# A change to a kernel

A Trainium2 kernel in Tile. Each change is traced through the code before it is run; then its result is given, and at the end why.

## The inputs

From the reference program:

~~~python
D_MODEL = 1024
BATCH = 1
SEQ = 128
DEPTH = 2
DEC_BATCH = 1
DEC_SEQ = 256
PAST_LEN = 128
GRID_W = 64
N_HEADS = 8
QK_NOPE = 64
QK_ROPE = 32
V_HEAD = 64
KV_LORA = 256
Q_LORA = 384
MLA_W = N_HEADS * V_HEAD
LRU_W = 512
LRU_BLOCKS = 8
LRU_BD = LRU_W // LRU_BLOCKS
LRU_C = 8.0
CONV_W = 4
CONV_LEFT = 2
D_FF = 2816
IN_W = Q_LORA + KV_LORA + QK_ROPE + 2 * LRU_W
IN_SPLITS = (Q_LORA, Q_LORA + KV_LORA, Q_LORA + KV_LORA + QK_ROPE, Q_LORA + KV_LORA + QK_ROPE + LRU_W)
MIX_W = MLA_W + LRU_W
N_MOD = 9
ALPHA = (2.0 * DEPTH) ** 0.25
BETA = (8.0 * DEPTH) ** -0.25
ROPE_BASE = 10000.0
ATTN_SCALE = 1.0 / math.sqrt(QK_NOPE + QK_ROPE)
Q_BLOCK = 128
LN_EPS = 1e-5
RMS_EPS = 1e-6
kernel_name = "hybrid_mla_rglru_diffusion_step"
_drawn_inputs = setup_inputs
def setup_inputs(seed: int = 0) -> dict:
    key = jax.random.key(seed)
    ks = iter(jax.random.split(key, 32))
    f32 = jnp.float32
    def nrm(shape, s):
        return jax.random.normal(next(ks), shape, f32) * s
    lam_u = jax.random.uniform(next(ks), (DEPTH, 2, LRU_W), f32, 0.9, 0.999)
    return {
        "x_prompt": nrm((BATCH, SEQ, D_MODEL), 1.0),
        "x_sample": nrm((DEC_BATCH, DEC_SEQ, D_MODEL), 1.0),
        "cache_ckv": nrm((DEC_BATCH, DEPTH, PAST_LEN, KV_LORA), 1.0),
        "cache_krope": nrm((DEC_BATCH, DEPTH, PAST_LEN, QK_ROPE), 1.0),
        "state_lru": nrm((DEC_BATCH, DEPTH, 2, LRU_W), 0.5),
        "c": nrm((DEC_BATCH, D_MODEL), 1.0),
        "c_ctx": nrm((D_MODEL,), 1.0),
        "w_mod": nrm((DEPTH, D_MODEL, N_MOD * D_MODEL), 0.5 * D_MODEL ** -0.5),
        "b_mod": nrm((DEPTH, N_MOD * D_MODEL), 0.02),
        "ln_g": 1.0 + nrm((DEPTH, 3, D_MODEL), 0.02),
        "ln_b": nrm((DEPTH, 3, D_MODEL), 0.02),
        "w_ffn_up": nrm((DEPTH, 2, D_MODEL, 2 * D_FF), D_MODEL ** -0.5),
        "w_ffn_down": nrm((DEPTH, 2, D_FF, D_MODEL), BETA * D_FF ** -0.5),
        "w_in": nrm((DEPTH, D_MODEL, IN_W), D_MODEL ** -0.5),
        "q_norm_g": 1.0 + nrm((DEPTH, Q_LORA), 0.02),
        "kv_norm_g": 1.0 + nrm((DEPTH, KV_LORA), 0.02),
        "w_uq": nrm((DEPTH, Q_LORA, N_HEADS * (QK_NOPE + QK_ROPE)), Q_LORA ** -0.5),
        "w_ukv": nrm((DEPTH, KV_LORA, N_HEADS * (QK_NOPE + V_HEAD)), KV_LORA ** -0.5),
        "conv_w": nrm((DEPTH, CONV_W, LRU_W), CONV_W ** -0.5),
        "conv_b": nrm((DEPTH, LRU_W), 0.02),
        "lru_w_a": nrm((DEPTH, 2, LRU_BLOCKS, LRU_BD, LRU_BD), LRU_BD ** -0.5),
        "lru_b_a": nrm((DEPTH, 2, LRU_W), 0.1),
        "lru_w_x": nrm((DEPTH, 2, LRU_BLOCKS, LRU_BD, LRU_BD), LRU_BD ** -0.5),
        "lru_b_x": nrm((DEPTH, 2, LRU_W), 0.1),
        "lru_lambda": jnp.log(lam_u) - jnp.log1p(-lam_u),
        "w_o": nrm((DEPTH, MIX_W, D_MODEL), BETA * MIX_W ** -0.5),
    }
def setup_inputs(seed=0):
    import zlib
    import numpy as np
    out = dict(_drawn_inputs(seed))
    spreads = {}
    factors = {'cache_ckv': 8.0,
     'cache_krope': 8.0,
     'state_lru': 6.961,
     'q_norm_g': 8.0,
     'kv_norm_g': 2.802,
     'w_uq': 4.656,
     'lru_b_a': 2.804}
    for name, (base, spread) in spreads.items():
        noise = np.random.default_rng([zlib.crc32(name.encode()), seed]).standard_normal(out[name].shape)
        drawn = base * np.exp(spread * noise) if base else spread * noise
        out[name] = __import__('jax').numpy.asarray(drawn.astype(out[name].dtype))
    for name, factor in factors.items():
        out[name] = (out[name] * factor).astype(out[name].dtype)
    return out
~~~

## The kernel

This version passes the check below. Parts that the changes do not touch are left out, as marked.

~~~python
import math
from contextlib import ExitStack
import concourse.bass as bass
import concourse.tile as tile
from concourse import mybir
from concourse.masks import make_identity
from concourse._compat import with_exitstack
F32 = mybir.dt.float32
F32R = mybir.dt.float32r
AF = mybir.ActivationFunctionType
ALU = mybir.AluOpType
AX = mybir.AxisListType
PSUM = bass.MemoryType.PSUM
P = 128
D = 1024
KD = D // P
NC_TOK = 128
NL_TOK = 256
T = NC_TOK + NL_TOK
PAST = 128
DEPTH = 2
GRID_W = 64
H = 8
DN = 64
DR = 32
DV = 64
KV = 256
QL = 384
LW = 512
NLC = LW // P
LBD = 64
LRU_C = 8.0
CONV_W = 4
DFF = 2816
NF = DFF // P
O_CQ, O_KV, O_KR, O_UX, O_UG = 0, 384, 640, 672, 1184
N_MOD = 9
WM_AHEAD = 3
PIECE_AHEAD = 150
CHAIN_AHEAD = 200
ALPHA = (2.0 * DEPTH) ** 0.25
ATTN_SCALE = 1.0 / math.sqrt(DN + DR)
LN_EPS = 1e-5
RMS_EPS = 1e-6
ROPE_BASE = 10000.0
GELU_C = math.sqrt(2.0 / math.pi)
COND = ((0, NC_TOK), (NC_TOK, T))
@with_exitstack
def hybrid_step_kernel(ctx: ExitStack, tc: tile.TileContext, A):
    nc = tc.nc
    const = ctx.enter_context(tc.tile_pool(name="const", bufs=1))
    act = ctx.enter_context(tc.tile_pool(name="act", bufs=1))
    stage = ctx.enter_context(tc.tile_pool(name="stage", bufs=3))
    split_pool = ctx.enter_context(tc.tile_pool(name="split", bufs=3))
    wmp = ctx.enter_context(tc.tile_pool(name="wmp", bufs=3))
    tmp = ctx.enter_context(tc.tile_pool(name="tmp", bufs=2))
    ps_a = ctx.enter_context(tc.tile_pool(name="ps_a", bufs=4, space=PSUM))
    ps_g = ctx.enter_context(tc.tile_pool(name="ps_g", bufs=1, space=PSUM))
    ps_m = ctx.enter_context(tc.tile_pool(name="ps_m", bufs=3, space=PSUM))
    n_ps = [0]
    def acc_tile():
        n_ps[0] += 1
        return ps_a.tile([P, 512], F32, tag="acc", name=f"acc{n_ps[0]}")
    def misc_tile():
        n_ps[0] += 1
        return ps_m.tile([P, 512], F32, tag="ms", name=f"ms{n_ps[0]}")
    ident = const.tile([P, P], F32, name="ident")
    make_identity(nc, ident)
    ones32 = const.tile([P, 32], F32, name="ones32")
    nc.vector.memset(ones32, 1.0)
    mean_w = const.tile([P, P], F32, name="mean_w")
    nc.vector.memset(mean_w, 1.0 / D)
    mhalf = const.tile([P, 4], F32, name="mhalf")
    nc.vector.memset(mhalf, -0.5)
    def selector(name, entries, n):
        t = const.tile([P, n], F32, name=name)
        nc.vector.memset(t, 0.0)
        for row, col, v in entries:
            nc.vector.memset(t[row : row + 1, col : col + 1], v)
        return t
    sel_kv = selector("sel_kv", [(0, 0, 1 / KV), (32, 0, 1 / KV)], 1)
    sel_q = selector("sel_q", [(0, 0, 1 / QL), (32, 0, 1 / QL), (64, 0, 1 / QL)], 1)
    groups = [
        [("c", A["c"].rearrange("b (r p) -> (b r) p", p=P)),
         ("c_ctx", A["c_ctx"].rearrange("(r p) -> r p", p=P)),
         ("b_mod0", A["b_mod"][0].rearrange("(r p) -> r p", p=P)),
         ("conv_w", A["conv_w"].rearrange("l k (r p) -> (l k r) p", p=P))],
        [("b_mod1", A["b_mod"][1].rearrange("(r p) -> r p", p=P)),
# ... lines 89 to 98 left out
    vec = {}
    def load_small(gi):
        rows = sum(ap.shape[0] for _, ap in groups[gi])
        nat = tmp.tile([P, P], F32, tag="nat", name=f"nat{gi}")
        r = 0
        for _, ap in groups[gi]:
            nc.sync.dma_start(nat[r : r + ap.shape[0], :], ap)
            r += ap.shape[0]
        ps = misc_tile()
        nc.tensor.transpose(ps[:, :rows], nat[:rows, :], ident[:rows, :rows])
        t = const.tile([P, rows], F32, name=f"small{gi}")
# ... lines 110 to 115 left out
    sil = const.tile([P, KD, 32], F32, name="sil")
    nc.vector.memset(sil, 0.0)
    nc.scalar.activation(sil[:, :, 0:1], vec["c_ctx"].unsqueeze(2), AF.Silu)
    nc.scalar.activation(sil[:, :, 1:2], vec["c"].unsqueeze(2), AF.Silu)
    modv = [const.tile([P, N_MOD, KD, 2], F32, name=f"modv{l}") for l in range(DEPTH)]
    class Pump:
        def __init__(self, groups):
            self.steps = []
            for gi, (mods, c0, c1) in enumerate(groups):
                nk = 2 if len(mods) * (c1 - c0) <= KD else 1
                self.steps += [(gi, mods, c0, c1, k, nk) for k in range(0, KD, nk)]
            self.tiles, self.loaded, self.done = {}, 0, 0
        def load(self, ahead):
            while self.loaded < min(len(self.steps), self.done + ahead):
                gi, mods, c0, c1, k, nk = self.steps[self.loaded]
                wm = wmp.tile([P, 2 * D], F32, tag="wm", name=f"wm{gi}_{k}")
                w = (c1 - c0) * P
                joined = len(mods) > 1 and w == D and all(x == (mods[0][0], mods[0][1] + i) for i, x in enumerate(mods))
                parts = [(mods[0], len(mods) * w)] if joined else [(x, w) for x in mods]
                o = 0
                for (l, m), n in parts:
                    src = A["w_mod"][l, k * P : (k + nk) * P, m * D + c0 * P : m * D + c0 * P + n]
                    nc.sync.dma_start(wm[:, o : o + nk * n].rearrange("p (k c) -> p k c", k=nk),
                                      src.rearrange("(k p) c -> p k c", p=P))
                    o += nk * n
                self.tiles[self.loaded] = wm
                self.loaded += 1
        def step(self, n=1):
            for _ in range(n):
                self.load(1)
                gi, mods, c0, c1, k0, nk = self.steps[self.done]
                wm = self.tiles.pop(self.done)
                nm, ncc = len(mods), c1 - c0
                n = nm * ncc * 32
                if k0 == 0:
                    self.ps = ps_g.tile([P, 512], F32, tag="gm", name=f"gm{gi}")
                wv = wm[:, : nm * nk * ncc * P].rearrange("p (m k x g i) -> p k g m x i", m=nm, k=nk, x=ncc, g=4)
                for kk in range(nk):
                    k = k0 + kk
                    for g in range(4):
                        nc.tensor.matmul(self.ps[32 * g : 32 * g + 32, :n], sil[:, k, :], wv[:, kk, g],
                                         start=(k == 0), stop=(k == KD - 1))
                self.done += 1
                if k0 + nk == KD:
                    tt = tmp.tile([P, 16, 32], F32, tag="gmt", name=f"gmt{gi}", bufs=1)
                    nc.vector.transpose(tt.rearrange("p a b -> p (a b)")[:, :n], self.ps[:, :n])
                    for i, (l, m) in enumerate(mods):
                        nc.vector.tensor_tensor(
                            modv[l][:, m, c0:c1], tt[:, i * ncc : (i + 1) * ncc, 0:2],
                            vec[f"b_mod{l}"][:, m * KD + c0 : m * KD + c1].unsqueeze(2).to_broadcast([P, ncc, 2]), op=ALU.add)
    half = KD // 2
    pump = Pump([([(0, 0), (0, 1)], 0, half), ([(0, 0), (0, 1)], half, KD)]
                + [(g, 0, KD) for g in ([(0, 2), (0, 3)], [(0, 4), (0, 5)], [(0, 6), (0, 7)], [(0, 8), (1, 0)],
                                        [(1, 1), (1, 2)], [(1, 3), (1, 4)], [(1, 5), (1, 6)], [(1, 7)], [(1, 8)])])
    X = act.tile([P, KD, T], F32, name="X")
    def h_tiles(name):
        hh = act.tile([P, KD, T], F32R, tag="hh", name=f"hh_{name}")
        hl = act.tile([P, KD, T], F32R, tag="hl", name=f"hl_{name}")
        return hh, hl
    def load_x(pool):
        xn = []
        for i in range(T // P):
            xn.append(pool.tile([P, D], F32, name=f"xn{i}"))
            nc.sync.dma_start(xn[i], A["x_prompt"][0] if i == 0 else A["x_sample"][0, (i - 1) * P : i * P])
        for c in range(KD):
            ps = acc_tile()
            for i in range(T // P):
                nc.tensor.transpose(ps[:, i * P : (i + 1) * P], xn[i][:, c * P : (c + 1) * P], ident)
            nc.scalar.mul(X[:, c, :], ps[:, :T], ALPHA)
    def split_affine(hh, hl, c, G, B):
        h32 = tmp.tile([P, T], F32, tag="t1", bufs=3, name=f"h32_{n_ps[0]}_{c}")
        for r, (t0, t1) in enumerate(COND):
            nc.scalar.activation(hh[:, c, t0:t1], X[:, c, t0:t1], AF.Identity,
                                 bias=B[:, c, r : r + 1], scale=G[:, c, r : r + 1])
            if c % 2:
                nc.scalar.activation(h32[:, t0:t1], X[:, c, t0:t1], AF.Identity,
                                     bias=B[:, c, r : r + 1], scale=G[:, c, r : r + 1])
            else:
                nc.vector.tensor_scalar(h32[:, t0:t1], X[:, c, t0:t1], G[:, c, r : r + 1], B[:, c, r : r + 1],
                                        op0=ALU.mult, op1=ALU.add)
        nc.vector.tensor_tensor(hl[:, c, :], h32, hh[:, c, :].bitcast(F32), op=ALU.subtract)
    n_w = [0]
    def load_w(parts, turn=None):
        n_w[0] += 1
        ws = stage.tile([P, 2048], F32, tag="ws", name=f"ws{n_w[0]}")
        for view, src in parts:
            nc.sync.dma_start(view(ws), src)
        if turn is not None:
            turn(ws)
        return ws
    def load_rows(w, r0, nk, c0, ncol):
        def view(t):
            return t[:, : nk * ncol].rearrange("p (k c) -> p k c", c=ncol)
        return view(load_w([(view, w[r0 : r0 + nk * P, c0 : c0 + ncol].rearrange("(k p) c -> p k c", p=P))]))
    def piece(src):
        n_w[0] += 1
        _, a, b = src.shape
        parts = []
        for tag in ("wh", "wl"):
            t = split_pool.tile([P, 1024], F32R, tag=tag, name=f"{tag}{n_w[0]}")
            parts.append(t[:, : a * b].rearrange("p (a b) -> p a b", b=b))
        with tc.high_priority(offset=PIECE_AHEAD):
            nc.scalar.copy(parts[0], src)
            nc.vector.tensor_tensor(parts[1], src, parts[0].bitcast(F32), op=ALU.subtract)
        return parts
    def mm3(ps, wh, wl, xh, xl, start, stop):
        nc.tensor.matmul(ps, wh, xh, start=start, stop=False)
        nc.tensor.matmul(ps, wh, xl, start=False, stop=False)
        nc.tensor.matmul(ps, wl, xh, start=False, stop=stop)
    def product(ps, w, col, hh, hl, nk=KD):
        wh, wl = piece(w[:, :, col : col + P])
        for k in range(nk):
            mm3(ps, wh[:, k], wl[:, k], hh[:, k, :], hl[:, k, :], k == 0, k == nk - 1)
    def rstd_columns(ps, n, eps, name):
        v = tmp.tile([P, 4], F32, tag="v4", name=f"v_{name}")
        nc.vector.tensor_scalar(v[:, :n], ps, 1.0, eps, op0=ALU.mult, op1=ALU.add)
        r = tmp.tile([P, 4], F32, tag="r4", name=f"r_{name}")
        nc.gpsimd.tensor_tensor(r[:, :n], v[:, :n], mhalf[:, :n], op=ALU.pow)
        return r
    class Residual:
        def __init__(self, name, gate):
            self.name, self.gate = name, gate
            self.sums = [tmp.tile([P, T], F32, tag=f"sum{i}", name=f"sum{i}_{name}", bufs=1) for i in range(2)]
        def add(self, c, ps):
            last = c == KD - 1
            with tc.high_priority(offset=CHAIN_AHEAD) if last else ExitStack():
# ... lines 242 to 245 left out
                if c > 0:
                    sq = tmp.tile([P, T], F32, tag="sq", name=f"sq_{self.name}_{c}", bufs=3)
# ... lines 248 to 250 left out
            if not last:
                nc.gpsimd.tensor_tensor(self.sums[0], X[:, 0, :] if c == 1 else self.sums[0], X[:, c, :], op=ALU.add)
                nc.gpsimd.tensor_tensor(self.sums[1], self.sums[1], sq, op=ALU.add)
                if c == KD - 2:
                    pa = misc_tile()
                    for j in range(2):
                        self.columns(pa, j, self.sums[j])
                    self.part = tmp.tile([P, 3, 2], F32, tag="pa", name=f"pa_{self.name}", bufs=1)
                    nc.vector.tensor_copy(self.part, pa[:, :6].rearrange("p (a b) -> p a b", b=2))
            else:
                self.tail = (X[:, c, :], sq)
        def columns(self, pt, j, src):
            for i in range(T // P):
                nc.tensor.matmul(pt[:, 2 * i + j : 2 * i + j + 1], src[:, i * P : (i + 1) * P], mean_w[:, 0:1],
                                 start=True, stop=True)
        def moments(self, broadcast):
            name = self.name
            with tc.high_priority(offset=CHAIN_AHEAD):
                pt, pm = misc_tile(), None
                self.columns(pt, 0, self.tail[0])
                if broadcast:
                    pm = misc_tile()
                    nc.tensor.matmul(pm[:, :T], mean_w, self.sums[0], start=True, stop=False)
                    nc.tensor.matmul(pm[:, :T], mean_w, self.tail[0], start=False, stop=True)
                self.columns(pt, 1, self.tail[1])
                mv = tmp.tile([P, 3, 2], F32, tag="mv", name=f"mv_{name}")
                nc.vector.tensor_tensor(mv, pt[:, :6].rearrange("p (a b) -> p a b", b=2), self.part, op=ALU.add)
                m2 = tmp.tile([P, 4], F32, tag="m2", name=f"m2_{name}")
                nc.vector.tensor_tensor(m2[:, :3], mv[:, :, 0], mv[:, :, 0], op=ALU.mult)
                nc.vector.scalar_tensor_tensor(m2[:, :3], mv[:, :, 1], LN_EPS, m2[:, :3], op0=ALU.add, op1=ALU.subtract)
                rs = tmp.tile([P, 4], F32, tag="r4", name=f"r_{name}")
                nc.gpsimd.tensor_tensor(rs[:, :3], m2[:, :3], mhalf[:, :3], op=ALU.pow)
            return pm, mv, rs
        def normalise(self):
            pm, _, rs = self.moments(True)
            pr = misc_tile()
            for i in range(3):
                nc.tensor.matmul(pr[:, i * P : (i + 1) * P], rs[:, i : i + 1].to_broadcast([P, P]), ident, start=True, stop=True)
            for c in range(KD):
                nc.vector.tensor_tensor(X[:, c, :], X[:, c, :], pm[:, :T], op=ALU.subtract)
                nc.vector.tensor_tensor(X[:, c, :], X[:, c, :], pr[:, :T], op=ALU.mult)
                yield c
    class LastResidual(Residual):
        def __init__(self, name, gate):
            super().__init__(name, gate)
            t = [wmp.tile([P, 2 * D], F32, tag="wm", name=f"last{i}") for i in range(3)]
            self.rows = [t[0][:, :D], t[0][:, D:], t[1][:, :D]]
            self.g, self.b = t[2][:, :D], t[2][:, D:]
            l = DEPTH - 1
            nc.sync.dma_start(self.g, A["ln_g"][l, 2].partition_broadcast(P))
            nc.sync.dma_start(self.b, A["ln_b"][l, 2].partition_broadcast(P))
        def add(self, c, ps):
            super().add(c, ps)
            pt = misc_tile()
            for i in range(3):
                nc.tensor.transpose(pt[:, i * P : (i + 1) * P], X[:, c, i * P : (i + 1) * P], ident)
            for i in range(3):
                (nc.vector.tensor_copy if i == 2 else nc.scalar.copy)(self.rows[i][:, c * P : (c + 1) * P], pt[:, i * P : (i + 1) * P])
        def finish(self, dsts):
            _, mv, rs = self.moments(False)
            for i, dst in enumerate(dsts):
                r = self.rows[i]
                for h in range(2):
                    s = slice(h * D // 2, (h + 1) * D // 2)
                    nc.vector.scalar_tensor_tensor(r[:, s], r[:, s], mv[:, i, 0:1], self.g[:, s], op0=ALU.subtract, op1=ALU.mult)
                    nc.vector.scalar_tensor_tensor(r[:, s], r[:, s], rs[:, i : i + 1], self.b[:, s], op0=ALU.mult, op1=ALU.add)
                    nc.sync.dma_start(dst[:, s], r[:, s])
    def boundary_vectors(l, s, nl, nm):
        g = vec["ln_g"][:, (3 * l + s) * KD : (3 * l + s + 1) * KD]
        b = vec["ln_b"][:, (3 * l + s) * KD : (3 * l + s + 1) * KD]
        gb, bb = (x.unsqueeze(2).to_broadcast([P, KD, 2]) for x in (g, b))
        G = tmp.tile([P, KD, 2], F32, tag="G", name=f"G{l}{s}")
        B = tmp.tile([P, KD, 2], F32, tag="B", name=f"B{l}{s}")
        ag = tmp.tile([P, 2, KD], F32, tag="ag", name=f"ag{l}{s}")
        nc.vector.scalar_tensor_tensor(G, modv[nl][:, nm + 1], 1.0, gb, op0=ALU.add, op1=ALU.mult)
        nc.vector.scalar_tensor_tensor(B, modv[nl][:, nm + 1], 1.0, bb, op0=ALU.add, op1=ALU.mult)
        nc.vector.tensor_tensor(B, B, modv[nl][:, nm], op=ALU.add)
        nc.vector.tensor_scalar_mul(ag[:, 0], g, ALPHA)
        nc.vector.tensor_scalar_mul(ag[:, 1], b, ALPHA)
        return G, B, ag
    def next_input(res, l, s, nl, nm, steps):
        G, B, ag = boundary_vectors(l, s, nl, nm)
        hh, hl = h_tiles(f"{nl}{nm}")
        pump.step(steps)
        for c in res.normalise():
            split_affine(hh, hl, c, G, B)
        for c in range(KD):
            nc.gpsimd.tensor_scalar(X[:, c, :], X[:, c, :], ag[:, 0, c : c + 1], ag[:, 1, c : c + 1],
                                    op0=ALU.mult, op1=ALU.add)
        return hh, hl
    def ffn(l, s, hh, hl, up_steps, down_steps, first=None, residual=Residual):
        wu, wd = A["w_ffn_up"][l, s], A["w_ffn_down"][l, s]
        with tc.tile_pool(name=f"ffn{l}{s}", bufs=1) as fp:
            gh = fp.tile([P, NF, T], F32R, name=f"gh{l}{s}")
            gl = fp.tile([P, NF, T], F32R, name=f"gl{l}{s}")
            for j in range(NF // 2):
                if j == 0 and first is not None:
                    wg, wx = first
                else:
                    wg, wx = (load_rows(wu, 0, KD, o + 2 * P * j, 2 * P) for o in (0, DFF))
                for i in range(2):
                    f = 2 * j + i
                    pg, px = acc_tile(), acc_tile()
                    product(pg[:, :T], wg, i * P, hh, hl)
                    product(px[:, :T], wx, i * P, hh, hl)
                    a = tmp.tile([P, T], F32, tag="t1", bufs=3, name=f"a{l}{s}_{f}")
                    nc.scalar.activation(a, pg[:, :T], AF.Silu)
                    nc.vector.tensor_tensor(a, a, px[:, :T], op=ALU.mult)
                    nc.scalar.copy(gh[:, f, :], a)
                    nc.vector.tensor_tensor(gl[:, f, :], a, gh[:, f, :].bitcast(F32), op=ALU.subtract)
                    if f >= 4 and up_steps:
                        pump.load(WM_AHEAD)
                        pump.step()
                        up_steps -= 1
            m = 2 if s == 0 else 8
            gate = tmp.tile([P, KD, 2], F32, tag="gate", name=f"gate{l}{s}")
            nc.vector.tensor_scalar_mul(gate, modv[l][:, m], 0.5)
            res = residual(f"f{l}{s}", gate)
            for j in range(KD // 2):
                pp = [acc_tile(), acc_tile()]
                for f0, nf in ((0, 8), (8, 8), (16, 6)):
                    w = load_rows(wd, f0 * P, nf, 2 * P * j, 2 * P)
                    if down_steps:
                        pump.load(WM_AHEAD)
                        pump.step()
                        down_steps -= 1
                    for i in range(2):
                        wh, wl = piece(w[:, :, i * P : (i + 1) * P])
                        for f in range(nf):
                            mm3(pp[i][:, :T], wh[:, f], wl[:, f],
                                gh[:, f0 + f, :], gl[:, f0 + f, :], f0 + f == 0, f0 + f == NF - 1)
                for i in range(2):
                    res.add(2 * j + i, pp[i])
        return res
    def token_scale(sq_chunks, sel, eps, name):
        st = misc_tile()
        n = len(sq_chunks)
        for g, sq in enumerate(sq_chunks):
            nc.tensor.matmul(st[32 * g : 32 * g + 32, :T], ones32, sq, start=True, stop=True)
        sb = tmp.tile([P, T], F32, tag="st", name=f"st_{name}", bufs=1)
        nc.vector.tensor_copy(sb[: 32 * n], st[: 32 * n, :T])
        pt = misc_tile()
        for i in range(3):
            nc.tensor.matmul(pt[:, i : i + 1], sb[: 32 * n, i * P : (i + 1) * P], sel[: 32 * n], start=True, stop=True)
        rs = rstd_columns(pt[:, :3], 3, eps, name)
        pr = misc_tile()
# ... lines 397 to 399 left out
    def mixer(l, hh, hl, steps):
        w_in = A["w_in"][l]
        with ExitStack() as es:
            def pool(name, **kw):
                return tc.tile_pool(name=f"{name}{l}", bufs=1, reuse_waits="tile", **kw)
            mp = es.enter_context(pool("mix"))
            kr = mp.tile([P, 512], F32, name=f"kr{l}")
            rr = mp.tile([P, T], F32, name=f"rr{l}")
            ckh = mp.tile([P, 2, 512], F32R, name=f"ckh{l}")
            ckl = mp.tile([P, 2, 512], F32R, name=f"ckl{l}")
            cqh = mp.tile([P, 3, T], F32R, name=f"cqh{l}")
            cql = mp.tile([P, 3, T], F32R, name=f"cql{l}")
            us = [mp.tile([P, T], F32, name=f"uc{l}{c}") for c in range(NLC)]
# ... lines 413 to 415 left out
            ckv = lp.tile([P, 2, 512], F32, name=f"ckv{l}")
# ... lines 417 to 424 left out
            nat = tmp.tile([P, KV], F32, tag="sq", bufs=3, name=f"cn{l}")
            nc.sync.dma_start(nat, A["cache_ckv"][0, l])
            natr = tmp.tile([P, DR], F32, tag="sq", bufs=3, name=f"crn{l}")
# ... lines 428 to 436 left out
            for j in range(2):
# ... lines 438 to 441 left out
                sq = tmp.tile([P, T], F32, tag="sq", name=f"sqkv{l}{j}", bufs=3)
# ... lines 443 to 457 left out
            ob = tmp.tile([P, KV], F32, tag="sq", name=f"ob{l}", bufs=3)
            nc.scalar.copy(ob, ps[:, :KV])
            nc.sync.dma_start(A["o_ckv"][0, l], ob)
            def turn(ws):
                v = ws[:, : KD * P].rearrange("p (k c) -> p k c", c=P)
                nc.gpsimd.tensor_copy(v[:, :, 96:112], v[:, :, 80:96])
                nc.gpsimd.tensor_copy(v[:, :, 112:128], v[:, :, 64:80])
# ... lines 465 to 469 left out
            krm = tmp.tile([P, T], F32, tag="t1", bufs=3, name=f"krm{l}")
# ... lines 471 to 477 left out
            ob = tmp.tile([P, DR], F32, tag="obr", name=f"obr{l}", bufs=1)
# ... lines 479 to 482 left out
            for j in range(3):
# ... lines 484 to 488 left out
                sq = tmp.tile([P, T], F32, tag="sq", name=f"sqq{l}{j}", bufs=3)
                nc.scalar.activation(sq, ps[:, :T], AF.Square)
                sqs.append(sq)
                h32 = tmp.tile([P, T], F32, tag="t1", bufs=3, name=f"cq32{l}{j}")
# ... lines 493 to 499 left out
            def gate_branch(c):
                if c % 2 == 0:
                    w_g[0] = load_rows(w_in, 0, KD, O_UG + c * P, 2 * P)
                ps = acc_tile()
                product(ps[:, :T], w_g[0], (c % 2) * P, hh, hl)
                s2 = tmp.tile([P, T], F32, tag="t1", bufs=3, name=f"gu{l}{c}")
                nc.scalar.activation(s2, ps[:, :T], AF.Square, scale=math.sqrt(0.044715))
                nc.vector.scalar_tensor_tensor(s2, s2, 1.0, ps[:, :T], op0=ALU.add, op1=ALU.mult)
                nc.scalar.activation(s2, s2, AF.Tanh, scale=GELU_C)
                nc.vector.scalar_tensor_tensor(s2, s2, 1.0, ps[:, :T], op0=ALU.add, op1=ALU.mult)
                nc.vector.scalar_tensor_tensor(us[c], us[c], 0.5, s2, op0=ALU.mult, op1=ALU.mult)
# ... lines 511 to 514 left out
            vt = qkv.tile([P, 4, H * DV], F32, name=f"vt{l}")
# ... lines 516 to 523 left out
            def turn_q(ws):
                v = ws[:, :1536].rearrange("p (x e) -> p x e", e=P)
                nc.gpsimd.tensor_copy(v[:, :, 96:112], v[:, :, 80:96])
                nc.gpsimd.tensor_copy(v[:, :, 112:128], v[:, :, 64:80])
            def keys(hf):
                kT[hf] = qkv.tile([P, 4, 512], F32, tag="kT", name=f"kT{l}{hf}")
                wh, wl = piece(w_kv[:, :, 0, 256 * hf : 256 * hf + 256])
                for j in range(2):
                    ps = acc_tile()
                    for k in range(2):
                        mm3(ps, wh[:, k, j * P : (j + 1) * P], wl[:, k, j * P : (j + 1) * P], ckh[:, k, :], ckl[:, k, :], k == 0, k == 1)
                    nc.vector.tensor_copy(kT[hf][0:64, 2 * j, :], ps[0:64])
                    nc.scalar.copy(kT[hf][0:64, 2 * j + 1, :], ps[64:128])
                for h in range(4):
                    nc.sync.dma_start(kT[hf][64:96, h, :], kr[64:96, :])
            def values():
                wh, wl = piece(w_kv[:, :, 1, :])
                for t in range(4):
                    ps = acc_tile()
                    for k in range(2):
                        mm3(ps, ckh[:, k, t * P : (t + 1) * P], ckl[:, k, t * P : (t + 1) * P], wh[:, k], wl[:, k], k == 0, k == 1)
                    (nc.scalar.copy if t % 2 else nc.vector.tensor_copy)(vt[:, t, :], ps)
            def queries(hf):
                qT[hf] = qkv.tile([P, 4, T], F32, tag="qT", name=f"qT{l}{hf}")
# ... lines 548 to 550 left out
                for j in range(4):
# ... lines 552 to 557 left out
                    t2 = tmp.tile([P, T], F32, tag="t1", bufs=3, name=f"qr2{l}{hf}{j}")
# ... lines 559 to 575 left out
            for hp in range(H // 2):
# ... lines 577 to 580 left out
                ops = ps_m.tile([P, 512], F32, tag="ms", name=f"pv{l}{hp}")
                pTs = []
                for e in range(2):
# ... lines 584 to 587 left out
                    mx = tmp.tile([P, 4], F32, tag="mx", name=f"mx{l}{h}")
# ... lines 589 to 592 left out
                    pr_ = sp.tile([P, 896], F32, tag="p", name=f"p{l}{h}", bufs=2)
                    sm = tmp.tile([P, 4], F32, tag="sm", name=f"sm{l}{h}")
# ... lines 595 to 601 left out
                    pT = sp.tile([P, 896], F32, tag="pT", name=f"pT{l}{h}", bufs=2)
# ... lines 603 to 624 left out
                nc.vector.tensor_tensor(ml[:, hp, :], ops[:, :T], mh[:, hp, :].bitcast(F32), op=ALU.subtract)
            pump.step(steps)
            res = Residual(f"m{l}", modv[l][:, 5])
            for j in range(KD // 2):
# ... lines 629 to 637 left out
    def conv(l, c, u, ps):
        def wk(k):
            i = (l * CONV_W + k) * NLC + c
            return vec["conv_w"][:, i : i + 1]
        nc.scalar.activation(u, ps[:, :T], AF.Identity, bias=vec["conv_b"][:, l * NLC + c : l * NLC + c + 1], scale=wk(2))
        for k in (0, 1, 3):
            s = k - 2
            for t0, t1 in COND:
                o0, o1 = max(t0, t0 - s), min(t1, t1 - s)
                nc.vector.scalar_tensor_tensor(u[:, o0:o1], ps[:, o0 + s : o1 + s], wk(k), u[:, o0:o1],
                                               op0=ALU.mult, op1=ALU.add)
    def load_gates(l):
# ... lines 650 to 657 left out
        ws = stage.tile([P, 2048], F32, tag="ws", name=f"wsg{l}")
        nc.gpsimd.memset(ws, 0.0)
        for view, src in ws_parts:
            nc.sync.dma_start(view(ws), src)
        return ws.rearrange("p (y c m) -> p y c m", y=4, c=NLC)
    def lru_steps(l, lp, gw, us):
        st = {}
        def gates(c):
            uh = lp.tile([P, T], F32R, tag="uch", name=f"uch{l}{c}")
            ul = lp.tile([P, T], F32R, tag="ucl", name=f"ucl{l}{c}")
# ... lines 668 to 670 left out
            tr, ti = (lp.tile([P, 2, T], F32, tag=n, name=f"{n}{l}{c}", bufs=2) for n in ("tr", "ti"))
# ... lines 672 to 678 left out
        def decay(c):
            tr, ti = st[c]
            av, s = (lp.tile([P, 2, T], F32, tag=n, name=f"{n}{l}{c}", bufs=b) for n, b in (("av", 1), ("s", 1)))
            for d in range(2):
                ix = (l * 2 + d) * NLC + c
                k = half_l[:, ix : ix + 1]
                nc.scalar.activation(av[:, d], tr[:, d], AF.Exp, bias=k, scale=k)
                nc.scalar.activation(tr[:, d], tr[:, d], AF.Tanh, bias=k, scale=k)
                nc.vector.scalar_tensor_tensor(ti[:, d], ti[:, d], 1.0, us[c], op0=ALU.add, op1=ALU.mult)
            nc.scalar.activation(s, av, AF.Square)
            nc.vector.scalar_tensor_tensor(tr, s, 1.0, tr, op0=ALU.add, op1=ALU.mult)
            st[c].append(av)
        def scan(c):
            tr, ti, av = st[c]
            nc.vector.tensor_tensor(ti, tr, ti, op=ALU.mult)
            for d in range(2):
                ix = (l * 2 + d) * NLC + c
                for t0, t1, init in ((0, P, 0.0), (P, T, vec["state"][:, ix : ix + 1])):
                    sl = slice(t0, t1) if d == 0 else slice(t1 - 1, t0 - 1 if t0 else None, -1)
                    nc.vector.tensor_tensor_scan(tr[:, d, sl], av[:, d, sl], ti[:, d, sl], init, op0=ALU.mult, op1=ALU.add)
                e = P - 1 if d == 0 else 0
                nc.scalar.copy(stf[:, ix : ix + 1], tr[:, d, e : e + 1])
            nc.vector.tensor_tensor(us[c], tr[:, 0], tr[:, 1], op=ALU.add)
# ... lines 702 to 717 left out
    G0 = const.tile([P, KD, 2], F32, name="G0")
    hh, hl = h_tiles("in")
    with tc.tile_pool(name="init", bufs=1, side="right", reuse_waits="tile") as ip:
        pump.load(3)
        load_x(ip)
    first = [load_rows(A["w_ffn_up"][0, 0], 0, KD, o, 2 * P) for o in (0, DFF)]
# ... lines 724 to 731 left out
    tab = const.tile([P, T], F32, name="tab")
    nc.sync.dma_start(tab, A["tab"])
    stf = const.tile([P, DEPTH * 2 * NLC], F32, name="stf")
    hb = const.tile([P, 2, 16], F32, name="hb")
    nc.vector.tensor_scalar_mul(hb[:, 0], vec["b_a"], 0.5)
    nc.vector.tensor_scalar_mul(hb[:, 1], vec["b_x"], 0.5)
    half_l = const.tile([P, 16], F32, name="half_l")
    lam = vec["lam"]
    sp_t = [const.tile([P, 16], F32, name=f"spt{i}") for i in range(4)]
# ... lines 741 to 756 left out
    for l in range(DEPTH):
        res = ffn(l, 0, hh, hl, *((8, 8) if l == 0 else (4, 0)), first=first if l == 0 else None)
        hh, hl = next_input(res, l, 0, l, 3, 4 if l == 0 else 2)
        res = mixer(l, hh, hl, 4 if l == 0 else 6 + 4)
        hh, hl = next_input(res, l, 1, l, 6, 4)
        last = l + 1 == DEPTH
        res = ffn(l, 1, hh, hl, *((0, 0) if last else (4, 8)), residual=LastResidual if last else Residual)
        if not last:
            hh, hl = next_input(res, l, 2, l + 1, 0, 4)
    res.finish([A["o_prompt"][0], A["o_sample"][0, :P], A["o_sample"][0, P:]])
    ps = misc_tile()
    nc.tensor.transpose(ps[:16, :P], stf, ident)
    so = tmp.tile([P, P], F32, tag="nat", name="so")
    nc.vector.tensor_copy(so[:16], ps[:16, :P])
    nc.sync.dma_start(A["o_state"].rearrange("b l d (r p) -> (b l d r) p", p=P), so[:16])
_INS = ["x_prompt", "x_sample", "cache_ckv", "cache_krope", "state_lru", "c", "c_ctx", "w_mod", "b_mod", "ln_g", "ln_b",
        "w_ffn_up", "w_ffn_down", "w_in", "q_norm_g", "kv_norm_g", "w_uq", "w_ukv", "conv_w", "conv_b", "lru_w_a",
        "lru_b_a", "lru_w_x", "lru_b_x", "lru_lambda", "w_o"]
_OUTS = [("o_prompt", (1, 128, 1024)), ("o_sample", (1, 256, 1024)), ("o_ckv", (1, 2, 128, 256)),
         ("o_krope", (1, 2, 128, 32)), ("o_state", (1, 2, 2, 512))]
def _constants():
# ... lines 778 to 784 left out
    tab[64:96, NC_TOK:] = np.tile(np.cos(ang).astype(np.float32).T, (2, 1))
# ... lines 786 to 789 left out
def kernel(**inputs):
# ... lines 791 to 797 left out
    data = {n: _np.ascontiguousarray(inputs[n]) for n in _INS}
    data.update(_constants())
    for name, a in data.items():
        arrays[f"in_{name}_dram"] = a
        aps[name] = nc.dram_tensor(f"in_{name}_dram", a.shape, _mybir.dt.from_np(a.dtype), kind="ExternalInput").ap()
    for name, shape in _OUTS:
        aps[name] = nc.dram_tensor(f"{name}_dram", shape, F32, kind="ExternalOutput").ap()
# ... lines 805 to 809 left out
~~~

## The check

Each version is built for the chip and then run in the instruction-level simulator with its race detector on. The run must end, and the outputs must be finite and agree with the reference within bounds. A version can fail by a data race, a semaphore race, a deadlock, NaN or inf, wrong values, a read of memory that it has not written, or a refusal by the build. The simulator fills memory that was never written with NaN and refuses most reads of bytes that still belong to an earlier tile. Tile gives a tile its slot at its first write; tiles of one tag take their slots in the order in which the code first writes them, while other ready work may be reordered; a deadlock over slots is found when the kernel is built.

## Change 1, to the kernel above

~~~diff
--- before.py
+++ after.py
@@ -45,6 +45,16 @@
 ROPE_BASE = 10000.0
 GELU_C = math.sqrt(2.0 / math.pi)
 COND = ((0, NC_TOK), (NC_TOK, T))
+H2 = KD // 2
+def by_vector(*mods):
+    return [([x], c, c + H2, True) for x in mods for c in (0, H2)]
+def by_tensor(*mods):
+    return [(list(mods), 0, KD, False)]
+PUMPED = (by_vector((0, 2), (0, 3), (0, 4), (0, 5)) + by_tensor((0, 6), (0, 7)) + by_tensor((0, 8), (1, 0))
+          + by_vector((1, 1), (1, 3), (1, 4)) + by_tensor((1, 2)) + by_tensor((1, 5), (1, 6)) + by_tensor((1, 7), (1, 8)))
+PLAN = ((range(4, 16), range(0, 4)), (range(2, 14), ()), (range(2, 2), ()), ((), ()))
+NEXT_STEPS = (3, 3, 3, 3, 3)
+MIX_STEPS = (10, 10)
 @with_exitstack
 def hybrid_step_kernel(ctx: ExitStack, tc: tile.TileContext, A):
     nc = tc.nc
@@ -70,6 +80,8 @@
     nc.vector.memset(ones32, 1.0)
     mean_w = const.tile([P, P], F32, name="mean_w")
     nc.vector.memset(mean_w, 1.0 / D)
+    zeros = const.tile([P, 6], F32, name="zeros")
+    nc.vector.memset(zeros, 0.0)
     mhalf = const.tile([P, 4], F32, name="mhalf")
     nc.vector.memset(mhalf, -0.5)
     def selector(name, entries, n):
@@ -117,17 +129,21 @@
     nc.vector.memset(sil, 0.0)
     nc.scalar.activation(sil[:, :, 0:1], vec["c_ctx"].unsqueeze(2), AF.Silu)
     nc.scalar.activation(sil[:, :, 1:2], vec["c"].unsqueeze(2), AF.Silu)
+    rows = const.tile([P, 2, 32], F32, name="rows")
+    nc.vector.memset(rows, 0.0)
+    for r in range(2):
+        nc.vector.memset(rows[:, r, r : r + 1], 1.0)
     modv = [const.tile([P, N_MOD, KD, 2], F32, name=f"modv{l}") for l in range(DEPTH)]
     class Pump:
         def __init__(self, groups):
             self.steps = []
-            for gi, (mods, c0, c1) in enumerate(groups):
-                nk = 2 if len(mods) * (c1 - c0) <= KD else 1
-                self.steps += [(gi, mods, c0, c1, k, nk) for k in range(0, KD, nk)]
-            self.tiles, self.loaded, self.done = {}, 0, 0
+            for gi, (mods, c0, c1, vector) in enumerate(groups):
+                nk = 2 * KD // (len(mods) * (c1 - c0))
+                self.steps += [(gi, mods, c0, c1, k, nk, vector) for k in range(0, KD, nk)]
+            self.tiles, self.loaded, self.done, self.ready = {}, 0, 0, None
         def load(self, ahead):
             while self.loaded < min(len(self.steps), self.done + ahead):
-                gi, mods, c0, c1, k, nk = self.steps[self.loaded]
+                gi, mods, c0, c1, k, nk, _ = self.steps[self.loaded]
                 wm = wmp.tile([P, 2 * D], F32, tag="wm", name=f"wm{gi}_{k}")
                 w = (c1 - c0) * P
                 joined = len(mods) > 1 and w == D and all(x == (mods[0][0], mods[0][1] + i) for i, x in enumerate(mods))
@@ -142,31 +158,58 @@
                 self.loaded += 1
         def step(self, n=1):
             for _ in range(n):
+                self.finish()
                 self.load(1)
-                gi, mods, c0, c1, k0, nk = self.steps[self.done]
+                gi, mods, c0, c1, k0, nk, vector = self.steps[self.done]
                 wm = self.tiles.pop(self.done)
                 nm, ncc = len(mods), c1 - c0
-                n = nm * ncc * 32
+                w = nm * ncc * P
                 if k0 == 0:
-                    self.ps = ps_g.tile([P, 512], F32, tag="gm", name=f"gm{gi}")
-                wv = wm[:, : nm * nk * ncc * P].rearrange("p (m k x g i) -> p k g m x i", m=nm, k=nk, x=ncc, g=4)
-                for kk in range(nk):
-                    k = k0 + kk
-                    for g in range(4):
-                        nc.tensor.matmul(self.ps[32 * g : 32 * g + 32, :n], sil[:, k, :], wv[:, kk, g],
-                                         start=(k == 0), stop=(k == KD - 1))
+                    self.ps, self.fresh, self.sum = ps_g.tile([P, 512], F32, tag="gm", name=f"gm{gi}"), True, None
+                if vector:
+                    self.add_vector(gi, wm[:, : nk * w].rearrange("p (k c) -> p k c", k=nk), k0)
+                else:
+                    wv = wm[:, : nk * w].rearrange("p (m k c) -> p k m c", m=nm, k=nk)
+                    for kk in range(nk):
+                        self.add_tensor(sil[:, k0 + kk, :], wv[:, kk].rearrange("p m (x g i) -> p g m x i", g=4, i=32),
+                                        self.sum is None and k0 + kk == KD - 1)
                 self.done += 1
                 if k0 + nk == KD:
-                    tt = tmp.tile([P, 16, 32], F32, tag="gmt", name=f"gmt{gi}", bufs=1)
-                    nc.vector.transpose(tt.rearrange("p a b -> p (a b)")[:, :n], self.ps[:, :n])
-                    for i, (l, m) in enumerate(mods):
-                        nc.vector.tensor_tensor(
-                            modv[l][:, m, c0:c1], tt[:, i * ncc : (i + 1) * ncc, 0:2],
-                            vec[f"b_mod{l}"][:, m * KD + c0 : m * KD + c1].unsqueeze(2).to_broadcast([P, ncc, 2]), op=ALU.add)
+                    self.ready = (gi, mods, c0, c1)
+                    if not vector:
+                        self.finish()
+        def finish(self):
+            if self.ready is None:
+                return
+            gi, mods, c0, c1 = self.ready
+            nm, ncc, self.ready = len(mods), c1 - c0, None
+            if self.sum is not None:
+                for r in range(2):
+                    self.add_tensor(rows[:, r], self.sum[:, r].rearrange("p (m x g i) -> p g m x i", m=nm, g=4, i=32), r == 1)
+            for i, (l, m) in enumerate(mods):
+                tt = tmp.tile([P, ncc, 32], F32, tag="gmt", name=f"gmt{gi}{i}", bufs=1)
+                nc.vector.transpose(tt.rearrange("p a b -> p (a b)"), self.ps[:, i * ncc * 32 : (i + 1) * ncc * 32])
+                nc.vector.tensor_tensor(
+                    modv[l][:, m, c0:c1], tt[:, :, 0:2],
+                    vec[f"b_mod{l}"][:, m * KD + c0 : m * KD + c1].unsqueeze(2).to_broadcast([P, ncc, 2]), op=ALU.add)
+        def add_tensor(self, lhsT, wv, stop):
+            n = wv.shape[2] * wv.shape[3] * 32
+            for g in range(4):
+                nc.tensor.matmul(self.ps[32 * g : 32 * g + 32, :n], lhsT, wv[:, g], start=self.fresh, stop=stop)
+            self.fresh = False
+        def add_vector(self, gi, wv, k0):
+            first = self.sum is None
+            if first:
+                self.sum = tmp.tile([P, 2, wv.shape[2]], F32, tag="gsum", name=f"gsum{gi}", bufs=1)
+            for kk in range(wv.shape[1]):
+                for r in range(2):
+                    s = sil[:, k0 + kk, r : r + 1]
+                    if first and kk == 0:
+                        nc.vector.tensor_scalar_mul(self.sum[:, r], wv[:, kk], s)
+                    else:
+                        nc.vector.scalar_tensor_tensor(self.sum[:, r], wv[:, kk], s, self.sum[:, r], op0=ALU.mult, op1=ALU.add)
     half = KD // 2
-    pump = Pump([([(0, 0), (0, 1)], 0, half), ([(0, 0), (0, 1)], half, KD)]
-                + [(g, 0, KD) for g in ([(0, 2), (0, 3)], [(0, 4), (0, 5)], [(0, 6), (0, 7)], [(0, 8), (1, 0)],
-                                        [(1, 1), (1, 2)], [(1, 3), (1, 4)], [(1, 5), (1, 6)], [(1, 7)], [(1, 8)])])
+    pump = Pump([([(0, 0), (0, 1)], c, c + half, False) for c in (0, half)] + PUMPED)
     X = act.tile([P, KD, T], F32, name="X")
     def h_tiles(name):
         hh = act.tile([P, KD, T], F32R, tag="hh", name=f"hh_{name}")
@@ -233,6 +276,7 @@
         nc.gpsimd.tensor_tensor(r[:, :n], v[:, :n], mhalf[:, :n], op=ALU.pow)
         return r
     class Residual:
+        broadcast = True
         def __init__(self, name, gate):
             self.name, self.gate = name, gate
             self.sums = [tmp.tile([P, T], F32, tag=f"sum{i}", name=f"sum{i}_{name}", bufs=1) for i in range(2)]
@@ -252,38 +296,36 @@
                 nc.gpsimd.tensor_tensor(self.sums[0], X[:, 0, :] if c == 1 else self.sums[0], X[:, c, :], op=ALU.add)
                 nc.gpsimd.tensor_tensor(self.sums[1], self.sums[1], sq, op=ALU.add)
                 if c == KD - 2:
-                    pa = misc_tile()
+                    self.pt = misc_tile()
+                    nc.tensor.matmul(self.pt[:, :6], mean_w, zeros, start=True, stop=False)
                     for j in range(2):
-                        self.columns(pa, j, self.sums[j])
-                    self.part = tmp.tile([P, 3, 2], F32, tag="pa", name=f"pa_{self.name}", bufs=1)
-                    nc.vector.tensor_copy(self.part, pa[:, :6].rearrange("p (a b) -> p a b", b=2))
+                        self.columns(j, self.sums[j])
+                    if self.broadcast:
+                        self.pm = misc_tile()
+                        nc.tensor.matmul(self.pm[:, :T], mean_w, self.sums[0], start=True, stop=False)
             else:
                 self.tail = (X[:, c, :], sq)
-        def columns(self, pt, j, src):
+        def columns(self, j, src, stop=False):
             for i in range(T // P):
-                nc.tensor.matmul(pt[:, 2 * i + j : 2 * i + j + 1], src[:, i * P : (i + 1) * P], mean_w[:, 0:1],
-                                 start=True, stop=True)
-        def moments(self, broadcast):
+                nc.tensor.matmul(self.pt[:, 2 * i + j : 2 * i + j + 1], src[:, i * P : (i + 1) * P], mean_w[:, 0:1],
+                                 start=False, stop=stop and i == T // P - 1)
+        def moments(self):
             name = self.name
             with tc.high_priority(offset=CHAIN_AHEAD):
-                pt, pm = misc_tile(), None
-                self.columns(pt, 0, self.tail[0])
-                if broadcast:
-                    pm = misc_tile()
-                    nc.tensor.matmul(pm[:, :T], mean_w, self.sums[0], start=True, stop=False)
-                    nc.tensor.matmul(pm[:, :T], mean_w, self.tail[0], start=False, stop=True)
-                self.columns(pt, 1, self.tail[1])
-                mv = tmp.tile([P, 3, 2], F32, tag="mv", name=f"mv_{name}")
-                nc.vector.tensor_tensor(mv, pt[:, :6].rearrange("p (a b) -> p a b", b=2), self.part, op=ALU.add)
+                self.columns(0, self.tail[0])
+                self.columns(1, self.tail[1], stop=True)
+                if self.broadcast:
+                    nc.tensor.matmul(self.pm[:, :T], mean_w, self.tail[0], start=False, stop=True)
+                mv = self.pt[:, :6].rearrange("p (a b) -> p a b", b=2)
                 m2 = tmp.tile([P, 4], F32, tag="m2", name=f"m2_{name}")
-                nc.vector.tensor_tensor(m2[:, :3], mv[:, :, 0], mv[:, :, 0], op=ALU.mult)
+                nc.scalar.activation(m2[:, :3], mv[:, :, 0], AF.Square)
                 nc.vector.scalar_tensor_tensor(m2[:, :3], mv[:, :, 1], LN_EPS, m2[:, :3], op0=ALU.add, op1=ALU.subtract)
                 rs = tmp.tile([P, 4], F32, tag="r4", name=f"r_{name}")
                 nc.gpsimd.tensor_tensor(rs[:, :3], m2[:, :3], mhalf[:, :3], op=ALU.pow)
-            return pm, mv, rs
+            return mv, rs
         def normalise(self):
-            pm, _, rs = self.moments(True)
-            pr = misc_tile()
+            _, rs = self.moments()
+            pm, pr = self.pm, misc_tile()
             for i in range(3):
                 nc.tensor.matmul(pr[:, i * P : (i + 1) * P], rs[:, i : i + 1].to_broadcast([P, P]), ident, start=True, stop=True)
             for c in range(KD):
@@ -291,6 +333,7 @@
                 nc.vector.tensor_tensor(X[:, c, :], X[:, c, :], pr[:, :T], op=ALU.mult)
                 yield c
     class LastResidual(Residual):
+        broadcast = False
         def __init__(self, name, gate):
             super().__init__(name, gate)
             t = [wmp.tile([P, 2 * D], F32, tag="wm", name=f"last{i}") for i in range(3)]
@@ -307,12 +350,14 @@
             for i in range(3):
                 (nc.vector.tensor_copy if i == 2 else nc.scalar.copy)(self.rows[i][:, c * P : (c + 1) * P], pt[:, i * P : (i + 1) * P])
         def finish(self, dsts):
-            _, mv, rs = self.moments(False)
+            mv, rs = self.moments()
+            mean = tmp.tile([P, 4], F32, tag="v4", name=f"mean_{self.name}")
+            nc.vector.tensor_copy(mean[:, :3], mv[:, :, 0])
             for i, dst in enumerate(dsts):
                 r = self.rows[i]
                 for h in range(2):
                     s = slice(h * D // 2, (h + 1) * D // 2)
-                    nc.vector.scalar_tensor_tensor(r[:, s], r[:, s], mv[:, i, 0:1], self.g[:, s], op0=ALU.subtract, op1=ALU.mult)
+                    nc.vector.scalar_tensor_tensor(r[:, s], r[:, s], mean[:, i : i + 1], self.g[:, s], op0=ALU.subtract, op1=ALU.mult)
                     nc.vector.scalar_tensor_tensor(r[:, s], r[:, s], rs[:, i : i + 1], self.b[:, s], op0=ALU.mult, op1=ALU.add)
                     nc.sync.dma_start(dst[:, s], r[:, s])
     def boundary_vectors(l, s, nl, nm):
@@ -329,9 +374,10 @@
         nc.vector.tensor_scalar_mul(ag[:, 1], b, ALPHA)
         return G, B, ag
     def next_input(res, l, s, nl, nm, steps):
+        pump.step(steps)
+        pump.finish()
         G, B, ag = boundary_vectors(l, s, nl, nm)
         hh, hl = h_tiles(f"{nl}{nm}")
-        pump.step(steps)
         for c in res.normalise():
             split_affine(hh, hl, c, G, B)
         for c in range(KD):
@@ -358,11 +404,11 @@
                     nc.vector.tensor_tensor(a, a, px[:, :T], op=ALU.mult)
                     nc.scalar.copy(gh[:, f, :], a)
                     nc.vector.tensor_tensor(gl[:, f, :], a, gh[:, f, :].bitcast(F32), op=ALU.subtract)
-                    if f >= 4 and up_steps:
+                    if f in up_steps:
                         pump.load(WM_AHEAD)
                         pump.step()
-                        up_steps -= 1
             m = 2 if s == 0 else 8
+            pump.finish()
             gate = tmp.tile([P, KD, 2], F32, tag="gate", name=f"gate{l}{s}")
             nc.vector.tensor_scalar_mul(gate, modv[l][:, m], 0.5)
             res = residual(f"f{l}{s}", gate)
@@ -370,10 +416,9 @@
                 pp = [acc_tile(), acc_tile()]
                 for f0, nf in ((0, 8), (8, 8), (16, 6)):
                     w = load_rows(wd, f0 * P, nf, 2 * P * j, 2 * P)
-                    if down_steps:
+                    if 3 * j + f0 // 8 in down_steps:
                         pump.load(WM_AHEAD)
                         pump.step()
-                        down_steps -= 1
                     for i in range(2):
                         wh, wl = piece(w[:, :, i * P : (i + 1) * P])
                         for f in range(nf):
@@ -387,7 +432,7 @@
         n = len(sq_chunks)
         for g, sq in enumerate(sq_chunks):
             nc.tensor.matmul(st[32 * g : 32 * g + 32, :T], ones32, sq, start=True, stop=True)
-        sb = tmp.tile([P, T], F32, tag="st", name=f"st_{name}", bufs=1)
+        sb = tmp.tile([P, T], F32, tag="sum0", name=f"st_{name}", bufs=1)
         nc.vector.tensor_copy(sb[: 32 * n], st[: 32 * n, :T])
         pt = misc_tile()
         for i in range(3):
@@ -624,6 +669,7 @@
                 nc.scalar.copy(mh[:, hp, :], ops[:, :T])
                 nc.vector.tensor_tensor(ml[:, hp, :], ops[:, :T], mh[:, hp, :].bitcast(F32), op=ALU.subtract)
             pump.step(steps)
+            pump.finish()
             res = Residual(f"m{l}", modv[l][:, 5])
             for j in range(KD // 2):
                 w = load_rows(A["w_o"][l], 0, KD, 2 * P * j, 2 * P)
@@ -755,14 +801,14 @@
     nc.vector.tensor_tensor(half_l, half_l, na, op=ALU.add)
     nc.vector.tensor_scalar_mul(half_l, half_l, -0.5 * LRU_C)
     for l in range(DEPTH):
-        res = ffn(l, 0, hh, hl, *((8, 8) if l == 0 else (4, 0)), first=first if l == 0 else None)
-        hh, hl = next_input(res, l, 0, l, 3, 4 if l == 0 else 2)
-        res = mixer(l, hh, hl, 4 if l == 0 else 6 + 4)
-        hh, hl = next_input(res, l, 1, l, 6, 4)
         last = l + 1 == DEPTH
-        res = ffn(l, 1, hh, hl, *((0, 0) if last else (4, 8)), residual=LastResidual if last else Residual)
+        res = ffn(l, 0, hh, hl, *PLAN[2 * l], first=first if l == 0 else None)
+        hh, hl = next_input(res, l, 0, l, 3, NEXT_STEPS[3 * l])
+        res = mixer(l, hh, hl, MIX_STEPS[l])
+        hh, hl = next_input(res, l, 1, l, 6, NEXT_STEPS[3 * l + 1])
+        res = ffn(l, 1, hh, hl, *PLAN[2 * l + 1], residual=LastResidual if last else Residual)
         if not last:
-            hh, hl = next_input(res, l, 2, l + 1, 0, 4)
+            hh, hl = next_input(res, l, 2, l + 1, 0, NEXT_STEPS[2])
     res.finish([A["o_prompt"][0], A["o_sample"][0, :P], A["o_sample"][0, P:]])
     ps = misc_tile()
     nc.tensor.transpose(ps[:16, :P], stf, ident)
~~~

### Trace

1. The diff, hunk by hunk.
 - Constants: `PUMPED`, `PLAN`, `NEXT_STEPS`, `MIX_STEPS` set which modulation groups are pumped and when.
 - `zeros` [P,6] and `rows` [P,2,32] are new in `const`.
 - `Pump`: a `vector` flag, `nk = 2 * KD // (...)`, a deferred `finish`, `add_tensor`, `add_vector`; tag `gsum` (1 buffer) is new, `gmt` shrinks, `ps_g` stays at one bank.
 - `Residual`: `pt` and `pm` become PSUM tiles opened at `c == KD - 2` and finished in `moments`; tags `pa` and `mv` go.
 - `LastResidual.finish`: `mean` under tag `v4`.
 - `next_input`: `pump.step(steps)` and `pump.finish()` move ahead of `boundary_vectors`.
 - `ffn`: steps are chosen by index membership; `pump.finish()` before `gate`.
 - `token_scale`: `sb` takes tag `sum0`. `mixer`: `pump.finish()` before its `Residual`.
 - Main loop: counts come from the tables.

2. Are the new small operands written before use? `nc.vector.memset(zeros, 0.0)` and `nc.vector.memset(rows, 0.0)` cover them whole, then `rows[:, r, r : r + 1]` is set to 1.0. Product with `rows[:, r]` sends the partition sum to output row r of each 32-row quadrant and zero to the others. Row 0 carries `sil[..., 0]` (`c_ctx`) and row 1 carries `c`, the same order as `tt[:, :, 0:2]` expects. Closed.

3. Does the vector path read `self.sum` unwritten? On the first call `first` is true, and at `kk == 0` both r are written by `tensor_scalar_mul`; kk = 1, 2, 3 accumulate. On the second step (k0 = 4) `first` is false and all four kk accumulate. `sum` is [P,2,512] and `wv` is [P,4,512], which is 2048 columns of `wm`. All are SBUF operands on the Vector engine. Tile orders the reads and writes of this tile. Closed.

4. Do the start flags of the vector group break the sum in `ps_g`? With `self.fresh` true, r = 0 issues four matmuls, one per 32-partition quadrant, each with start; then `fresh` is false and r = 1 adds. The Trainium skill's PSUM page gives a zero region as one bank by the quadrants written, so the four starts do not clear each other. For a tensor group the first `add_tensor` starts and `k0 + kk == KD - 1` stops. The single bank is reused only after `self.finish()` at the head of `step`, whose transpose reads precede the next group's first write. Closed.

5. Do `pt` and `pm` hold up across the longer life? `nc.tensor.matmul(self.pt[:, :6], mean_w, zeros, start=True, stop=False)` clears the bank's bits, writes zeros in columns 0 to 5 and sets their bits. Every `columns` call then adds with `start=False`. For i = 0 and j = 0 it touches column 0; for i = 2 and j = 1 column 5. Two contributions land in each column: the sum of chunks 0 to 6, then chunk 7. Only the final column-5 matmul carries stop; the PSUM page states that `last_mm` has no observable effect. `pm` has its own tile, so its start clears a different bank. Slots: `pt`, `pm`, `pr` are three of `ps_m`'s three; in `LastResidual`, `pt` plus the local transpose tile fit. Closed as far as printed.

6. Are the new PSUM reads legal? `nc.scalar.activation(m2[:, :3], mv[:, :, 0], AF.Square)` is ScalarE from PSUM. The following `scalar_tensor_tensor` has one PSUM tensor (`mv[:, :, 1]`) and one SBUF tensor (`m2`). `mean` is copied to SBUF before being used as a scalar. GpSimd reads only `m2` and `mhalf`, both SBUF.

7. SBUF growth: `gsum` adds 4096 bytes and `rows` 256, while `st` (1536), half of `gmt` (1024), `pa` and `mv` go. Net is under 2 KiB; the total cannot be formed from the printed lines.

8. How many steps exist now? First two groups: 2 mods by 4 chunks, nk = 16 // 8 = 2, so 4 steps each: indices 0 to 7. Vector (0,2) to (0,5): eight groups, nk = 4, 2 steps each: 8 to 23. (0,6)(0,7): nk = 1: 24 to 31. (0,8)(1,0): 32 to 39. Vector (1,1), (1,3), (1,4): six groups of 2: 40 to 51. (1,2) alone: 8 chunks, nk = 2, 4 steps: 52 to 55. (1,5)(1,6): 56 to 63. (1,7)(1,8): 64 to 71. Total 72.

9. How many are taken before the first `ffn`? Those lines are left out, but the count follows from the passing version. Its list also has 8 + 7·8 + 4 + 4 = 72 steps, and its visible takes are 16 + 4 + 4 + 4 + 12 + 4 + 4 + 2 + 10 + 4 = 64. More than 8 beforehand would index past `self.steps`, and fewer would leave (1,8) unfinished. So 8, and the diff does not touch those lines.

10. Run the new tables from `done` = 8. `PLAN[0]`: f = 4..15 gives 12, reaching 20; down indices 0..3 give 4, reaching 24. The layer-0 gate reads (0,2), complete at 12. `NEXT_STEPS[0]` reaches 27; (0,3) and (0,4) are ready. `MIX_STEPS[0]` reaches 37; (0,5) is ready. `NEXT_STEPS[1]` reaches 40; (0,6) to (1,0) are complete. `PLAN[1]`: f = 2..13 gives 12, reaching 52, so (1,1), (1,3), (1,4) are accumulated; (0,8) is ready for the gate. `NEXT_STEPS[2]` reaches 55; boundary vectors need (1,0) and (1,1), both ready.

11. Now layer 1's first `ffn`. `PLAN[2]` is `(range(2, 2), ())`, and `range(2, 2)` is empty, so `if f in up_steps` never holds. `done` stays 55. Group (1,2) owns steps 52, 53, 54, 55; only k0 = 0, 2, 4 have run, and k0 = 6 (step 55) has not. Can `pump.finish()` before `gate` close it? `self.ready` is set only under `if k0 + nk == KD`, and 4 + 2 is 6, so `finish` returns at `if self.ready is None`.

12. The next line is `nc.vector.tensor_scalar_mul(gate, modv[l][:, m], 0.5)` with l = 1 and m = 2. The only writer of `modv[1][:, 2]` is the `finish` of that group, traced later by the `step` in `next_input`. No `memset` covers `modv`; it is a `const` tile with a single buffer, and the other slices written do not overlap m = 2. A dependency tracker can only make the later write wait for this read. The read meets unwritten bytes on every schedule.

13. Further on: 55 + 3 + 10 + 3 = 71, so step 71 never runs either, and (1,7) and (1,8) stay unwritten where `next_input(res, l, 1, l, 6, ...)` reads `modv[1]` at m = 7. That is a second, later instance of the same shortage.

14. Weighing: the flags, operands and PSUM groupings close; the step count is short by one, certain on any schedule. The first meeting is the gate of layer 1's first `ffn`, reading never-written `modv[1][:, 2]`, which the simulator holds as NaN and which would spread to X if not stopped. The forecast is a read of unwritten memory, with NaN as its visible form.

Verdict before the run: it reads memory that it has not written, or goes out of bounds (chance of passing: 3 in 100).

### Result

The version read memory that it had not written, or went out of bounds.

~~~text
RuntimeError: Attempt to read data for sbuf tensor modv1_122 (id: 18) accessed memory that's uninitialized
~~~

## Trying a fix

Steps 11 and 12 found this fault: `modv1_122` is the `modv1` tile whose m = 2 slice the gate reads with `done` at 55. A repair must supply one step before that gate; `range(2, 3)` does so, and it also supplies the step missing in step 13.

~~~diff
--- before.py
+++ after.py
@@ -53,5 +53,5 @@
 PUMPED = (by_vector((0, 2), (0, 3), (0, 4), (0, 5)) + by_tensor((0, 6), (0, 7)) + by_tensor((0, 8), (1, 0))
           + by_vector((1, 1), (1, 3), (1, 4)) + by_tensor((1, 2)) + by_tensor((1, 5), (1, 6)) + by_tensor((1, 7), (1, 8)))
-PLAN = ((range(4, 16), range(0, 4)), (range(2, 14), ()), (range(2, 2), ()), ((), ()))
+PLAN = ((range(4, 16), range(0, 4)), (range(2, 14), ()), (range(2, 3), ()), ((), ()))
 NEXT_STEPS = (3, 3, 3, 3, 3)
 MIX_STEPS = (10, 10)
~~~

At f = 2 step 55 runs, which completes (1,2) before the gate, and `done` becomes 56. The later takes of 3, 10 and 3 reach 59, 69 and exactly 72, so (1,5) to (1,8) precede their readers and nothing indexes past the list. No tag or buffer is added. The remaining risk is a fault hidden in the last layer, such as `LastResidual` with its new `mean`; the printed lines there look sound. Chance of passing: 91 in 100.

The patched version passed the check.

The run confirms that the shortage is gone and that the check found no further fault, in the last layer included; the patched version was not run on a chip. The patch cures the fault: step 55 now writes the slice before the gate. It adds one step inside layer 1's first `ffn` and gives up no part of the change. `range(2, 15)` in `PLAN[1]` would be another place; no run tested it. The eight steps taken beforehand, on which the forecast's 72 rests, are inferred across left-out lines.

## Why change 1 failed

The deciding rule is the check's: bytes never written may as a rule not be read. The step arithmetic comes from the code. Before the change, (1,1) and (1,2) formed one group, steps 40 to 47, and the counts had reached 52 before layer 1's first `ffn`, so the slice was written ahead of its gate.

On a chip (not run) the gate would hold half of whatever SBUF contained there, not the modulation values, so harm follows from the code.

The trace in hindsight. Steps 10 to 12 decided it: the recount of 52, then 55, and the unset `self.ready`. Recounted, the 72 steps, the 64 visible takes and the 8 before the first `ffn` hold. Step 9 rests on left-out lines, inferred from the old list's total; the result and the one-step repair agree with it. Step 7 leaves the space total open; the patched version built and passed, so it fits. Step 5 closes only on printed lines, and the patched version leaves it standing in the simulator. The second shortage, in step 13, went with the same repair.

To carry over. When a change moves deferred work into step tables, add up the steps from the start and check that each consumer comes after the last step of the group it reads, since a `finish` that waits for the last step does nothing one step early.
